# A change to a kernel

A Trainium2 kernel in Tile. Each change is traced through the code before it is run; then its result is given, and at the end why.

## The inputs

From the reference program:

~~~python
D_MODEL = 1024
BATCH = 1
SEQ = 2048
DEPTH = 1
CHUNK = 64
EXPAND = 2
E_A = EXPAND * D_MODEL // 2
E_B = EXPAND * D_MODEL // 2
A_GROUPS = 8
A_BLOCK = 128
B_GROUPS = 8
CONV_WIDTH = 31
PLE_DIM = 256
NORM_EPS = 1e-6
LN_EPS = 1e-5
N_IN = 3 * E_A + 3 * E_B + 2 * D_MODEL
SPLIT_IDX = [E_A, 2 * E_A, 3 * E_A, 3 * E_A + E_B, 3 * E_A + 2 * E_B,
             3 * E_A + 3 * E_B, 3 * E_A + 3 * E_B + D_MODEL]
kernel_name = "hybrid_gmlp_conformer_gated_trunk"
_drawn_inputs = setup_inputs
def setup_inputs(seed: int = 0) -> dict:
    key = jax.random.key(seed)
    ks = jax.random.split(key, 20)
    f32 = jnp.float32
    nrm = lambda k, shape, scale: jax.random.normal(k, shape, f32) * scale
    return {
        "x": nrm(ks[0], (BATCH, SEQ, D_MODEL), 1.0),
        "p": nrm(ks[1], (DEPTH, BATCH, SEQ, PLE_DIM), 1.0),
        "norm_g": 1.0 + nrm(ks[2], (DEPTH, D_MODEL), 0.05),
        "w_in": nrm(ks[3], (DEPTH, D_MODEL, N_IN), D_MODEL ** -0.5),
        "b_in": nrm(ks[4], (DEPTH, N_IN), 0.02),
        "a_ln_g": 1.0 + nrm(ks[5], (DEPTH, E_A), 0.05),
        "a_ln_b": nrm(ks[6], (DEPTH, E_A), 0.02),
        "a_ws": nrm(ks[7], (DEPTH, A_GROUPS, A_BLOCK, A_BLOCK), A_BLOCK ** -0.5),
        "a_bs": 1.0 + nrm(ks[8], (DEPTH, A_GROUPS, A_BLOCK), 0.1),
        "b_conv_w": nrm(ks[9], (DEPTH, CONV_WIDTH, E_B), CONV_WIDTH ** -0.5),
        "b_conv_b": nrm(ks[10], (DEPTH, E_B), 0.02),
        "b_gn_g": 1.0 + nrm(ks[11], (DEPTH, E_B), 0.05),
        "b_gn_b": nrm(ks[12], (DEPTH, E_B), 0.02),
        "w_pa": nrm(ks[13], (DEPTH, E_A, D_MODEL), E_A ** -0.5),
        "w_pb": nrm(ks[14], (DEPTH, E_B, D_MODEL), E_B ** -0.5),
        "w_out": nrm(ks[15], (DEPTH, D_MODEL, D_MODEL), D_MODEL ** -0.5),
        "ple_norm_g": 1.0 + nrm(ks[16], (DEPTH, D_MODEL), 0.05),
        "w_ple_gate": nrm(ks[17], (DEPTH, D_MODEL, D_MODEL), D_MODEL ** -0.5),
        "w_ple": nrm(ks[18], (DEPTH, PLE_DIM, D_MODEL), PLE_DIM ** -0.5),
        "final_g": 1.0 + nrm(ks[19], (D_MODEL,), 0.05),
    }
def setup_inputs(seed=0):
    import zlib
    import numpy as np
    out = dict(_drawn_inputs(seed))
    spreads = {}
    factors = {'b_in': 5.833,
     'a_ln_g': 6.916,
     'a_ln_b': 31.952,
     'a_bs': 3.316,
     'b_conv_b': 8.0,
     'b_gn_g': 5.645,
     'b_gn_b': 26.707,
     'ple_norm_g': 25.757}
    for name, (base, spread) in spreads.items():
        noise = np.random.default_rng([zlib.crc32(name.encode()), seed]).standard_normal(out[name].shape)
        drawn = base * np.exp(spread * noise) if base else spread * noise
        out[name] = __import__('jax').numpy.asarray(drawn.astype(out[name].dtype))
    for name, factor in factors.items():
        out[name] = (out[name] * factor).astype(out[name].dtype)
    return out
~~~

## The kernel

This version passes the check below.

~~~python
from contextlib import ExitStack
import concourse.bass as bass
import concourse.tile as tile
from concourse import mybir
from concourse._compat import with_exitstack
F32 = mybir.dt.float32
F32R = mybir.dt.float32r
AF = mybir.ActivationFunctionType
ALU = mybir.AluOpType
PSUM = bass.MemoryType.PSUM
P = 128
S = 2048
D = 1024
KT = D // P
TAPS = 31
HALO = TAPS - 1
PLE_K = 2
T = 512
NB = S // T
NT = T // P
RMS_EPS = 1e-6
LN_EPS = 1e-5
LATENCY, SAME = 130.0, {"dve": 60.0, "act": 60.0}
TABLE, DMA_NS, DMA_RATE = 1283.0, 2000.0, 360.0
WINDOW, GRACE, SWITCH = 1500, 50.0, 100
W = 2 * T
NS = S // W
WARM = 12
AHEAD, PACE = 12.0, (0.35, 0.35, 0.2, 0.65, 0.5)
LAG = (600, 600, 600, 600, 1000)
EARLY = 24
BUFS = {"B": 28, "c": 2, "d": 4, "w": 7, "r": 4, "s": 4, "a": 7, "n": 4}
ORDER = "G0 A0 z0 A1 G1 a0 b0 A2 z1 G2 a1 b1 A3 z2 G3 a2 b2 z3 a3 b3".split()
ORDER = [(o[0], int(o[1])) for o in ORDER]
PARTS = ("T1", "B11", "B22", "B21", "T2", "T3", "T4")
ALL = slice(0, T)
class Plan:
    def __init__(self, tc):
        self.tc = tc
        self.ops = []
        self.seen = {}
        self.rings = {}
        self.far = set()
        self.lag = 0
        self.rank = []
    def add(self, engine, ns, ins, out, *ins_, also=(), table=None):
        me, wait, tiles = len(self.ops), set(), set()
        aps = [(a, False) for a in ins_ if hasattr(a, "offset")] + [(a, True) for a in (out, *also)]
        for a, writes in aps:
            if a.space not in (bass.MemoryType.SB, PSUM) and a.name not in self.far:
                continue
            row = a.ap[0][0]
            first = a.offset % row
            last = first + sum(step * (n - 1) for step, n in a.ap[1:])
            past = self.seen.get(a.name)
            if past is None:
                past = self.seen[a.name] = []
                t = a.tensor
                self.rings.setdefault(t.tag, (t.tag_meta.bufs, []))[1].append(a.name)
            tiles.add(a.name)
            whole = a.space == PSUM
            over = [op for f, l, op, w in past if (w or writes) and (whole or (f <= last and first <= l))]
            wait.update(over)
            if writes:
                past[:] = [p for p in past if not (first <= p[0] and p[1] <= last)]
            past.append((first, last, me, writes))
        wait.discard(me)
        self.ops.append((engine, ns, ins, wait, tiles, table))
        self.rank.append(me + self.lag)
    def fix_order(self):
        ops, seq = self.ops, self.schedule()
        last = {}
        for i in seq:
            engine, many = ops[i][0], ops[i][2]
            for ins in many if isinstance(many, list) else [many]:
                if engine in last:
                    info = mybir.DependencyInfo(mybir.DependencyClass.NoSync, mybir.DependencyReason.DATA)
                    self.tc.add_manual_dep(ins.ins, last[engine], info, reason="plan")
                last[engine] = ins.ins.name
    def schedule(self):
        ops, rank = self.ops, self.rank
        n = len(ops)
        by_rank = sorted(range(n), key=lambda i: rank[i])
        users = [[] for _ in range(n)]
        left = [len(op[3]) for op in ops]
        for i, op in enumerate(ops):
            for p in op[3]:
                users[p].append(i)
        ring_of = {t: tag for tag, (_, ts) in self.rings.items() for t in ts}
        place = {t: k for _, ts in self.rings.values() for k, t in enumerate(ts)}
        uses = {}
        for op in ops:
            for t in op[4]:
                uses[t] = uses.get(t, 0) + 1
        opened = {tag: 0 for tag in self.rings}
        freed = {tag: [] for tag in self.rings}
        begun, last_use = set(), {}
        done = [0.0] * n
        cand = {e: set() for e in ("pe", "dve", "act", "dma")}
        ready = [0.0] * n
        for i in range(n):
            if not left[i]:
                cand[ops[i][0]].add(i)
        free = dict.fromkeys(cand, 0.0)
        table, order, oldest, gone = None, [], 0, [False] * n
        def slot(i):
            at = 0.0
            for t in ops[i][4]:
                if t in begun:
                    continue
                tag = ring_of[t]
                bufs = self.rings[tag][0]
                k = place[t]
                if opened[tag] != k:
                    return None
                if k >= bufs:
                    if len(freed[tag]) <= k - bufs:
                        return None
                    at = max(at, sorted(freed[tag])[k - bufs])
            return at
        while len(order) < n:
            while gone[by_rank[oldest]]:
                oldest += 1
            best = None
            for e, c in cand.items():
                picks = []
                for i in c:
                    if rank[i] > rank[by_rank[oldest]] + WINDOW:
                        continue
                    at = slot(i)
                    if at is not None:
                        picks.append((max(free[e], ready[i], at), i))
                if not picks:
                    continue
                t0 = min(picks)[0]
                near = [(t, i) for t, i in picks if t <= t0 + GRACE]
                start, i = min(near, key=lambda p: rank[p[1]] + (0 if ops[p[1]][5] in (None, table) else SWITCH))
                if best is None or start < best[0]:
                    best = (start, e, i)
            start, e, i = best
            ns = ops[i][1]
            if ops[i][5] not in (None, table) or isinstance(ops[i][2], list) and len(ops[i][2]) > 1:
                table = ops[i][5]
                ns += TABLE
            free[e] = start + ns
            done[i] = start + ns + (DMA_NS if e == "dma" else 0.0)
            cand[e].remove(i)
            gone[i] = True
            order.append(i)
            for t in ops[i][4]:
                if t not in begun:
                    begun.add(t)
                    opened[ring_of[t]] += 1
                uses[t] -= 1
                last_use[t] = max(last_use.get(t, 0.0), done[i] + LATENCY)
                if not uses[t]:
                    freed[ring_of[t]].append(last_use[t])
            for u in users[i]:
                same = ops[u][0] == e
                ready[u] = max(ready[u], done[i] + (SAME.get(e, 0.0) if same else LATENCY))
                left[u] -= 1
                if not left[u]:
                    cand[ops[u][0]].add(u)
        return order
class Sup:
    def __init__(self, s):
        self.s = s
        self.tok = slice(s * W, (s + 1) * W)
        self.at, self.raw, self.bv = {}, None, {}
        self.gu, self.sz, self.sg, self.hc = {}, {}, {}, {}
class Block:
    def __init__(self, i):
        self.i, self.s, self.h = i, i // 2, slice(i % 2 * T, i % 2 * T + T)
        self.tok = slice(i * T, (i + 1) * T)
        self.r = None
@with_exitstack
def hybrid_trunk_kernel(
    ctx, tc, x, xT, pT, w_s, w_v, w_pa, w_pa2, w_pb, w_pb2, w_out, w_pg, w_ple, wsT, bs, vecs, b_in, b_v, conv_w, consts, outT
):
    nc = tc.nc
    pe = nc.tensor
    cst = ctx.enter_context(tc.tile_pool(name="cst", bufs=1))
    sb = ctx.enter_context(tc.tile_pool(name="sb", bufs=1))
    psp = ctx.enter_context(tc.tile_pool(name="psp", bufs=1, space=PSUM))
    far = ctx.enter_context(tc.tile_pool(name="far", bufs=1, space=bass.MemoryType.DRAM))
    plan = Plan(tc)
    def tt(out, a, b, op):
        plan.add("dve", out.free_size() / 0.96 + 152, nc.vector.tensor_tensor(out, a, b, op), out, a, b)
    def stt(out, a, s, b, op0, op1):
        ins = nc.vector.scalar_tensor_tensor(out, a, s, b, op0, op1)
        plan.add("dve", out.free_size() / 0.96 + (152 if isinstance(s, float) else 211), ins, out, a, s, b)
    def ts(out, a, s0, s1, op0, op1=ALU.bypass):
        ins = nc.vector.tensor_scalar(out, a, s0, s1, op0, op1)
        plan.add("dve", out.free_size() / (0.96 if a.space == PSUM or out.free_size() < 256 else 1.92) + 170, ins, out, a, s0, s1)
    def ac(out, a, func, **kw):
        both = func == AF.Ln
        load = [nc.scalar.preload_act_table_set("natural_log_exp_and_others")] if both else []
        ins = nc.scalar.copy(out, a) if func == AF.Copy and not kw else nc.scalar.activation(out, a, func, **kw)
        table = None if func in (AF.Copy, AF.Identity, AF.Square) else AF.Ln if func == AF.Exp else func
        ns = out.free_size() / 1.2 + (163 if a.space == PSUM else 195) + 97 * sum(not isinstance(v, float) for v in kw.values())
        extra = [kw["accum_out"]] if "accum_out" in kw else []
        plan.add("act", ns, load + [ins], out, a, kw.get("bias"), kw.get("scale"), also=extra, table=table)
    def mm(out, lhsT, rhs, start, stop, **kw):
        n = rhs.free_size() / 2.4
        ns = 4 * n + 9 if rhs.dtype == F32 else n + 13.5
        plan.add("pe", ns, pe.matmul(out, lhsT=lhsT, rhs=rhs, start=start, stop=stop, **kw), out, lhsT, rhs)
    def words(a):
        return a.bitcast(F32) if a.dtype == F32R else a
    def dma(out, a):
        ns = 4 * P * out.free_size() / DMA_RATE
        plan.add("dma", ns, nc.sync.dma_start(words(out), words(a)), out, a)
    def memset(out, value):
        plan.add("dve", out.free_size() / 1.92 + 129, nc.vector.memset(out, value), out)
    def ring(tag, shape, dt=F32):
        return sb.tile([P, *shape], dt, name=tag, tag=tag, bufs=BUFS[tag])
    def work(dt=F32):
        return ring("a", [T], dt)
    class Tiles(list):
        pass
    def slots(n, dt=F32R):
        four = [[ring("B", [2, T], dt) for _ in range(n)] for _ in range(KT // 2)]
        out = []
        for i in range(n):
            out.append(Tiles(four[k // 2][i][:, k % 2, :] for k in range(KT)))
            out[i].tiles = [f[i] for f in four]
        return out
    def psum(tag="ps", bufs=6):
        return psp.tile([P, T], F32, name=tag, tag=tag, bufs=bufs)
    def dram(name, shape):
        t = far.tile([P, *shape], F32, name=name, tag=name)
        plan.far.add(t.name if hasattr(t, "name") else t[:].name)
        return t
    zero = work(F32R)
    memset(words(zero), 0.0)
    for _ in range(WARM):
        ps = psum()
        mm(ps, zero[:, :P], zero, True, True)
    eps = cst.tile([P, 2], F32, name="eps")
    memset(eps[:, 0:1], RMS_EPS)
    memset(eps[:, 1:2], LN_EPS)
    vec = cst.tile([P, 8, KT], F32, name="vec")
    g_x, g_aln, b_aln, b_cv, g_gn, b_gn, g_pl, g_fi = (vec[:, i, :] for i in range(8))
    half = cst.tile([P, 3, KT], F32, name="half")
    con = cst.tile([P, 2, P], F32, name="con")
    ident, o1024 = con[:, 0, :], con[:, 1, :]
    conr = cst.tile([P, 2, P], F32R, name="conr")
    centre, o128 = conr[:, 0, :], conr[:, 1, :]
    bi = cst.tile([P, 64], F32, name="bi")
    ws = cst.tile([P, KT, P], F32, name="ws")
    bt = cst.tile([P, KT, P], F32, name="bt")
    cw = cst.tile([P, KT, TAPS], F32, name="cw")
    shapes = {"xs": [3, 2 * NT], "bst": [2 * NT, 2, 6], "mv": [2 * NT, 2], "vs": [3, 2 * NT]}
    small = {k: cst.tile([P, *v], F32, name=k) for k, v in shapes.items()}
    def load_vectors():
        dma(vec, vecs)
    def load_constants():
        for i, g in enumerate((g_pl, g_fi)):
            ts(half[:, i, :], g, -0.5, None, ALU.mult)
        ts(half[:, 2, :], b_aln, float(D), None, ALU.mult)
        dma(con, consts[:, 0:2, :])
    def load_more_constants():
        con2 = work()[:, : 2 * P].rearrange("p (c i) -> p c i", i=P)
        dma(con2, consts[:, 2:4, :])
        ac(conr, con2, AF.Copy)
        dma(bi, b_in)
        dma(cw, conv_w)
        none = work()[:, : KT * HALO].rearrange("p (g i) -> p g i", i=HALO)
        memset(none, 0.0)
        dma(glu[:, :, :HALO], none)
    def setup_mixer():
        dma(ws, wsT)
        dma(bt, bs.partition_broadcast(P))
        memset(ws[64:128, :, 0:64], 0.0)
        for c in range(2):
            ps = psum()
            mm(ps, o1024, ws[:, 4 * c : 4 * c + 4, :], True, True)
            pv = ps.rearrange("p (g i) -> p g i", i=P)
            for j in range(4):
                g = 4 * c + j
                stt(bt[:, g, :], pv[:, j, :], half[:, 2, g : g + 1], bt[:, g, :], ALU.mult, ALU.add)
    kept_w = {}
    ple = dram("ple", [KT, S])
    part_a = dram("part_a", [KT, S])
    glu = dram("glu", [KT, HALO + S])
    far_of = [{k: dram(f"{k}{s}", [KT, W]) for k in ("V", "ya", "yb", "ga", "gb", "zb")} for s in range(NS)]
    for k in ("ya", "yb"):
        far_of[1][k + "sum"] = dram(k + "sum", [KT // 2, 4, T])
    far_of[1]["m"] = dram("m", [KT, W])
    def split(hi, lo, src):
        ac(hi, src, AF.Copy)
        tt(lo, src, words(hi), ALU.subtract)
    def load_w(w, n, keep=False, stay=False, use=True):
        shape = list(w.shape[1:])[1:]
        if stay:
            hi, lo = (ring("B", [2, T], F32R).rearrange("p c (k i) -> p (c k) i", i=P) for _ in range(2))
        else:
            hi, lo = ring("w", shape, F32R), ring("w", shape, F32R)
        kept = kept_w.get((w.name, n))
        if kept and use:
            for t, d in zip((hi, lo), kept):
                dma(t, d)
            return hi, lo
        raw = ring("r", shape)
        dma(raw, w[n])
        split(hi, lo, raw)
        if keep:
            kept = kept_w[w.name, n] = [dram(f"{w.name}_{n}{p}", shape) for p in "hl"]
            for t, d in zip((hi, lo), kept):
                dma(d, t)
        return hi, lo
    def load_units(s, w, pairs, keep=True):
        got = [[] for _ in pairs]
        if (w.name, pairs[0], 0) in kept_w:
            for i in range(7):
                for n, g in zip(pairs, got):
                    g.append(ring("w", [2, KT // 2, P], F32R))
                    dma(g[i], kept_w[w.name, n, i])
            return got
        src = []
        for n in pairs:
            raw = [ring("r", [2, T]) for _ in range(2)]
            for i in range(2):
                dma(raw[i], w[n, i].rearrange("p (c i) -> p c i", i=T))
            a21, a11, a22, a12 = raw[0][:, 0, :], raw[0][:, 1, :], raw[1][:, 0, :], raw[1][:, 1, :]
            src.append({"a21": a21, "a11": a11, "a22": a22, "a12": a12})
        def total(out, a, b):
            for q in src:
                q[out] = ring("s", [T])
                tt(q[out], q[a], q[b], ALU.add)
        total("s1", "a21", "a22")
        total("s2", "a11", "s1")
        for i, name in enumerate(("s1", "a11", "s4", "a12", "s2", "s3", "a22")):
            if name == "s4":
                total("s4", "a12", "s2")
            if name == "s3":
                total("s3", "a11", "a21")
            for n, q, g in zip(pairs, src, got):
                t = ring("w", [2, KT // 2, P], F32R)
                flat = t.rearrange("p c k i -> p c (k i)")
                split(flat[:, 0, :], flat[:, 1, :], q[name])
                g.append(t)
                if keep:
                    d = kept_w[w.name, n, i] = dram(f"{w.name}{n}_{i}", [2, KT // 2, P])
                    dma(d, t)
        return got
    def product(w, xh, xl, h=ALL):
        hi, lo = w
        ps = psum()[:, h]
        most = list(range(KT - 2))
        order = [(a, k) for k in most for a in "hm"] + [("l", k) for k in most] + [(a, k) for k in (KT - 2, KT - 1) for a in "hml"]
        for j, (a, k) in enumerate(order):
            mm(ps, (lo if a == "l" else hi)[:, k, :], (xl if a == "m" else xh)[k][:, h], j == 0, j == 3 * KT - 1)
        return ps
    def part(ps, w, x, start):
        n = KT // 2
        order = [(a, k) for k in range(n) for a in "hm"] + [("l", k) for k in range(n)]
        for j, (a, k) in enumerate(order):
            wk, xk = w[:, int(a == "l"), k, :], x[int(a == "m")][k]
            mm(ps, wk, xk, start and j == 0, j == 3 * n - 1, skip_group_check=True)
    def parts_of_unit(w, X):
        s1, a11, s4, a12, s2, s3, a22 = w
        e = psum()
        part(e, s1, X["T1"], True)
        p5 = work()
        ac(p5, e, AF.Copy, scale=-1.0)
        yield
        a = psum()
        part(a, a11, X["B11"], True)
        b = psum()
        ac(b, a, AF.Copy, scale=-1.0)
        yield
        part(e, s4, X["B22"], False)
        yield
        part(a, a12, X["B21"], False)
        yield
        part(b, s2, X["T2"], False)
        u2 = work()
        ac(u2, b, AF.Copy)
        tt(u2, e, u2, ALU.subtract)
        yield
        part(b, s3, X["T3"], False)
        tt(p5, b, p5, ALU.add)
        yield
        part(b, a22, X["T4"], False)
        return {(0, 0): a, (0, 1): u2, (1, 0): b, (1, 1): p5}
    def units(ws, X):
        todo, out = [parts_of_unit(w, X) for w in ws], {}
        while len(out) < len(ws):
            for i, u in enumerate(todo):
                try:
                    next(u)
                except StopIteration as end:
                    out[i] = end.value
        return [out[i] for i in range(len(ws))]
    def unit(w, X):
        return units([w], X)[0]
    def activated(got, func, n0):
        out = {}
        for (q, h), src in got.items():
            dst = src if src.space != PSUM else work()
            ac(dst, src, func, bias=bi[:, n0 + q : n0 + q + 1])
            out[q, h] = dst
        return out
    def rsqrt(v, e, out, h=ALL, t=None, y=None):
        if t is None:
            t, y = work()[:, h], work()[:, h]
        ac(t, v, AF.Ln, bias=eps[:, e : e + 1])
        ac(y, t, AF.Exp, scale=-0.5)
        ac(t, y, AF.Square)
        stt(t, v, (RMS_EPS, LN_EPS)[e], t, ALU.add, ALU.mult)
        stt(out, t, 3.0, y, ALU.subtract, ALU.mult)
    def rsqrt_small(v, e, out, tmp):
        ac(tmp, v, AF.Ln, bias=eps[:, e : e + 1])
        ac(out, tmp, AF.Exp, scale=-0.5)
        tt(tmp, out, out, ALU.mult)
        stt(tmp, v, (RMS_EPS, LN_EPS)[e], tmp, ALU.add, ALU.mult)
        stt(out, tmp, 3.0, out, ALU.subtract, ALU.mult)
        ts(out, out, -0.5, None, ALU.mult)
    def add_square(acc, src, first, sq):
        if first:
            ac(acc, src, AF.Square)
            return
        ac(sq, src, AF.Square)
        tt(acc, acc, sq, ALU.add)
    def p_split(i):
        b = blocks[i]
        b.ph, b.pl = (ring("d", [PLE_K, T], F32R) for _ in range(2))
        for k in range(PLE_K):
            p = work()
            dma(p, pT[:, k, b.tok])
            split(b.ph[:, k, :], b.pl[:, k, :], p)
    def st_ple(i, c, w):
        hi, lo = w
        b = blocks[i]
        for j in range(4):
            ps = psum()
            for k in range(PLE_K):
                wh, wl = hi[:, 2 * j + k, :], lo[:, 2 * j + k, :]
                mm(ps, wh, b.ph[:, k, :], k == 0, False)
                mm(ps, wh, b.pl[:, k, :], False, False)
                mm(ps, wl, b.ph[:, k, :], False, k == PLE_K - 1)
            t = work()
            ac(t, ps, AF.Copy)
            dma(ple[:, 4 * c + j, b.tok], t)
    def x_square(b, t):
        b.xs = small["xs"]
        xt = ring("r", [D])
        dma(xt, x[b.s * W + t * P : b.s * W + (t + 1) * P, :])
        ac(xt, xt, AF.Square, accum_out=b.xs[:, 0, t : t + 1])
    def x_rms(b, h):
        c = slice(h * NT, h * NT + NT)
        v, r, tmp = (b.xs[:, i, c] for i in range(3))
        ts(v, v, 1.0 / D, None, ALU.mult)
        rsqrt_small(v, 0, r, tmp)
    def x_spread(b, h):
        if h == 1:
            b.rx = ring("r", [2, T])
        ps, dg = psum(), work()
        for t in range(NT):
            r = b.xs[:, 1, h * NT + t : h * NT + t + 1]
            ts(dg[:, t * P : (t + 1) * P], ident, r, float(D), ALU.mult, ALU.mult)
        mm(ps, o1024, dg, True, True)
        ac(b.rx[:, h, :], ps, AF.Copy)
    def put(b, name, k, src):
        hi, lo = b.at[name]
        split(hi[k], lo[k], src)
    def x_raw(b, k):
        if k == 0:
            b.raw = slots(2)
        hi, lo = b.raw
        for kt in (k, 4 + k):
            xt = work()
            dma(xt, xT[:, kt, b.tok.start + T : b.tok.stop])
            ac(hi[kt], xt, AF.Copy, scale=g_x[:, kt : kt + 1])
            stt(lo[kt], xt, g_x[:, kt : kt + 1], words(hi[kt]), ALU.mult, ALU.subtract)
    def x_quarters(b, k):
        names = ("B11", "B21", "T1", "T2", "T3", "T4", "B22")
        for n in names:
            if k % 2 == 0:
                two = [ring("B", [2, T], F32R) for _ in range(2)]
                for hl, t in zip(b.at.setdefault(n, ([], [])), two):
                    hl.extend(t[:, i, :] for i in range(2))
        x1, x2 = (ring("r", [2, T]) for _ in range(2))
        for xt, kt in ((x1, k), (x2, 4 + k)):
            dma(xt, xT[:, kt, b.tok].rearrange("p (c i) -> p c i", i=T))
            stt(xt, xt, g_x[:, kt : kt + 1], b.rx, ALU.mult, ALU.mult)
        b11, b12, b21, b22 = x1[:, 0, :], x1[:, 1, :], x2[:, 0, :], x2[:, 1, :]
        put(b, "B11", k, b11)
        put(b, "B21", k, b21)
        tt(b11, b11, b12, ALU.subtract)
        put(b, "T1", k, b11)
        tt(b11, b22, b11, ALU.add)
        put(b, "T2", k, b11)
        tt(b12, b12, b22, ALU.subtract)
        put(b, "T3", k, b12)
        tt(b21, b21, b11, ALU.subtract)
        put(b, "T4", k, b21)
        put(b, "B22", k, b22)
    def st_v(b, h, j, w):
        c, kk = divmod(j, 4)
        hi, lo = w
        if kk == 0:
            b.vps, b.bst = [psum() for _ in range(NT)], small["bst"]
            if h == 1:
                b.bv[c] = ring("s", [T])
                dma(b.bv[c], b_v[c * T : (c + 1) * T].partition_broadcast(P))
        for k in range(2):
            kt = kk + 4 * k
            two = [x[kt] for x in b.raw] if h == 1 else [x[kk] for x in b.at[f"B{k + 1}1"]]
            for t in range(NT):
                hs, ls = (a[:, t * P : (t + 1) * P] for a in two)
                mm(b.vps[t], hs, hi[:, k, :], kt == 0, False)
                mm(b.vps[t], ls, hi[:, k, :], False, False)
                mm(b.vps[t], hs, lo[:, k, :], False, kt == KT - 1)
        if kk == 3:
            for t in range(NT):
                v = work()
                if h == 1:
                    r = b.xs[:, 1, h * NT + t : h * NT + t + 1]
                    stt(v, b.vps[t], r, b.bv[c], ALU.mult, ALU.add)
                else:
                    tt(v, b.vps[t], b.bv[c], ALU.add)
                ac(v, v, AF.Gelu_apprx_tanh)
                st = b.bst[:, h * NT + t, c, :]
                plan.add("dve", 682, nc.vector.bn_stats(st, v), st, v)
                dma(far_of[b.s]["V"][:, h * NT + t, c * T : (c + 1) * T], v)
    def v_rms(b):
        b.mv = mv = small["mv"]
        b.vs = s = small["vs"]
        for t in range(2 * NT):
            plan.add("dve", 80, nc.vector.bn_aggr(mv[:, t, :], b.bst[:, t]), mv[:, t, :], b.bst[:, t])
        ts(s[:, 0, :], mv[:, :, 1], 1.0, None, ALU.mult)
        rsqrt_small(s[:, 0, :], 1, s[:, 1, :], s[:, 2, :])
        stt(s[:, 2, :], mv[:, :, 0], -1.0, s[:, 1, :], ALU.mult, ALU.mult)
    def v_group(b, g):
        v = ring("r", [2 * NT, P])
        dma(v, far_of[b.s]["V"][:, :, g * P : (g + 1) * P])
        for t in range(2 * NT):
            ac(v[:, t, :], v[:, t, :], AF.Identity, scale=b.vs[:, 1, t : t + 1], bias=b.vs[:, 2, t : t + 1])
        return v
    def put_y(y, b, name, g, h):
        dma(far_of[b.s][name][:, g, h * T : (h + 1) * T], y)
    def st_u(b, j, w):
        b.gu[j] = activated(unit(w, b.at), AF.Gelu_apprx_tanh, 2 * j)
    def st_za(b, j, w):
        vs = [v_group(b, 2 * j + q) for q in range(2)]
        sz = activated(unit(w, b.at), AF.Silu, 16 + 2 * j)
        gu = b.gu.pop(j)
        for (q, h), z in sz.items():
            g = 2 * j + q
            pm = psum()
            for t in range(NT):
                mm(pm[:, t * P : (t + 1) * P], vs[q][:, h * NT + t, :], ws[:, g, :], t == 0, True, skip_group_check=True)
            u = gu[q, h]
            tt(z, z, u, ALU.mult)
            y3, p3 = (a.rearrange("p (t i) -> p t i", i=P) for a in (u, pm))
            stt(y3, p3, g_aln[:, g : g + 1], bt[:, g : g + 1, :].broadcast_to([P, NT, P]), ALU.mult, ALU.add)
            tt(u, u, z, ALU.mult)
            put_y(u, b, "ya", g, h)
    def st_keep(b, j, w, func, n0, name):
        keep_unit(b, j, unit(w, b.at), func, n0, name)
    def keep_unit(b, j, got, func, n0, name):
        for (q, h), t in activated(got, func, n0 + 2 * j).items():
            dma(far_of[b.s][name][:, 2 * j + q, h * T : (h + 1) * T], t)
        done.add((name, b.s, j))
    def st_gate(b, j, w):
        b.sg[j] = activated(unit(w, b.at), AF.Sigmoid, 32 + 2 * j)
    def st_ab(b, j, w):
        got, sg = unit(w, b.at), b.sg.pop(j)
        for (q, h), src in got.items():
            g = 2 * j + q
            t = sg[q, h]
            stt(t, src, bi[:, 24 + g : 25 + g], t, ALU.add, ALU.mult)
            at = HALO + b.s * W + h * T
            dma(glu[:, g, at : at + T], t)
        for q in range(2):
            conv(b, 2 * j + q)
    behind = []
    done = {None}
    def more(n=10**6):
        for i in range(n):
            if not behind or behind[0][1] not in done:
                return i
            behind.pop(0)[0]()
        return n
    def conv(b, g):
        a, hcs = [], []
        def load():
            hc = ring("c", [HALO + W])
            hcs.append(hc)
            dma(hc, glu[:, g, b.s * W : b.s * W + W + HALO])
        def tap(j):
            def go():
                plan.lag = LAG[pace.now]
                if j == 0:
                    a.extend(ring("d", [W]) for _ in range(2))
                src, dst, s = hcs[0][:, j : j + W], a[j % 2], cw[:, g, j : j + 1]
                if j == 0:
                    ac(dst, src, AF.Identity, bias=b_cv[:, g : g + 1], scale=s)
                elif j == 1:
                    ac(dst, src, AF.Copy, scale=s)
                else:
                    stt(dst, src, s, dst, ALU.mult, ALU.add)
                plan.lag = 0
            return go
        def mean():
            tt(a[0], a[0], a[1], ALU.add)
        def centred(h):
            c, sq = (t[:, h * T : (h + 1) * T] for t in a)
            hi, lo = ring("n", [T], F32R), ring("n", [T], F32R)
            split(hi, lo, c)
            xc = centred.xc = psum("pq", 2)
            mm(xc, centre, hi, True, False)
            mm(xc, centre, lo, False, True)
            ac(sq, xc, AF.Square)
            hi, lo = ring("n", [T], F32R), ring("n", [T], F32R)
            split(hi, lo, sq)
            var = centred.var = psum("pq", 2)
            mm(var, o128, hi, True, False)
            mm(var, o128, lo, False, True)
        def sums():
            plan.lag = LAG[pace.now]
            y_sums(b, "yb", g - KT // 2)
            plan.lag = 0
        def finish_b(h):
            y, t = (t[:, h * T : (h + 1) * T] for t in a)
            rsqrt(centred.var, 1, y, t=t, y=y)
            stt(y, centred.xc, -0.5, y, ALU.mult, ALU.mult)
            ac(y, y, AF.Silu, bias=b_gn[:, g : g + 1], scale=g_gn[:, g : g + 1])
            z = ring("n", [T])
            dma(z, far_of[b.s]["zb"][:, g, h * T : (h + 1) * T])
            tt(z, y, z, ALU.mult)
            put_y(z, b, "yb", g, h)
        behind.insert(max(0, len(behind) - EARLY), (load, None))
        behind.extend([(f, None) for f in [tap(j) for j in range(TAPS)] + [mean]])
        for h in range(2):
            behind.extend([(lambda h=h: centred(h), None), (lambda h=h: finish_b(h), ("zb", b.s, g // 2))])
        if b.s and g >= KT // 2:
            behind.append((sums, None))
    def y_sums(b, name, k):
        x1, x2 = (ring("r" if name == "ya" else "d", [2, T]) for _ in range(2))
        for t, kt in ((x1, k), (x2, 4 + k)):
            dma(t, far_of[b.s][name][:, kt, :].rearrange("p (c i) -> p c i", i=T))
        b11, b12, b21, b22 = x1[:, 0, :], x1[:, 1, :], x2[:, 0, :], x2[:, 1, :]
        tt(b11, b11, b12, ALU.subtract)
        tt(b12, b12, b22, ALU.subtract)
        tt(b22, b22, b11, ALU.add)
        tt(b21, b21, b22, ALU.subtract)
        for i, t in enumerate((x1, x2)):
            dma(far_of[b.s][name + "sum"][:, k, 2 * i : 2 * i + 2, :], t)
    def split_load(hi, lo, src):
        t = ring("d", [2, T])
        dma(t, src)
        split(hi, lo, t)
    def y_part(b, name, part):
        b.y = {} if not hasattr(b, "y") else b.y
        sums = {"T1": 0, "T3": 1, "T4": 2, "T2": 3}
        for k in (0, 2):
            if part in sums:
                src = far_of[b.s][name + "sum"][:, k : k + 2, sums[part], :]
            else:
                kt, h = 4 * (part[1] == "2") + k, T * (part[2] == "2")
                src = far_of[b.s][name][:, kt : kt + 2, h : h + T]
            two = [ring("B", [2, T], F32R) for _ in range(2)]
            split_load(*two, src)
            for hl, t in zip(b.y.setdefault((name, part), ([], [])), two):
                hl.extend(t[:, i, :] for i in range(2))
    def y_parts(b, name):
        for p in PARTS:
            y_part(b, name, p)
    def found(b, name):
        return {p: b.y[name, p] for p in PARTS}
    def gate_tile(b, name, n):
        t = work()
        dma(t, far_of[b.s][name][:, n, b.h])
        return t
    def y_load(b, name):
        b.y = {} if not hasattr(b, "y") else b.y
        b.y[name] = hi, lo = slots(2)
        for k in range(KT):
            t = work()
            dma(t, far_of[b.s][name][:, k, b.h])
            split(hi[k], lo[k], t)
    def st_pa(b, n, w):
        t = gate_tile(b, "ga", n)
        tt(t, product(w, *b.y["ya"]), t, ALU.mult)
        dma(part_a[:, n, b.tok], t)
    def st_pa2(b, js, ws):
        for j, got in zip(js, units(ws, found(b, "ya"))):
            for (q, h), src in got.items():
                n, i = 2 * j + q, blocks[2 * b.s + h]
                t = gate_tile(i, "ga", n)
                tt(t, src, t, ALU.mult)
                dma(part_a[:, n, i.tok], t)
    def m_load(b):
        b.mh, b.ml = slots(2)
        for k in (0, 2, 4):
            split_load(b.mh.tiles[k // 2], b.ml.tiles[k // 2], far_of[b.s]["m"][:, k : k + 2, b.h])
    def st_pb(b, n, w):
        if n == 0:
            b.mh, b.ml = slots(2)
        t, m = gate_tile(b, "gb", n), work()
        dma(m, part_a[:, n, b.tok])
        tt(t, product(w, *b.y["yb"]), t, ALU.mult)
        tt(t, m, t, ALU.add)
        split(b.mh[n], b.ml[n], t)
    def st_pb2(b, js, ws):
        for j, got in zip(js, units(ws, found(b, "yb"))):
            for q, h in ((0, 1), (1, 1), (0, 0), (1, 0)):
                src, n, i = got[q, h], 2 * j + q, blocks[2 * b.s + h]
                t, m = gate_tile(i, "gb", n), work()
                dma(m, part_a[:, n, i.tok])
                tt(t, src, t, ALU.mult)
                tt(t, m, t, ALU.add)
                if n < 6:
                    dma(far_of[b.s]["m"][:, n, i.h], t)
                else:
                    split(i.mh[n], i.ml[n], t)
    def st_out(b, n, w, h=ALL, first=None):
        first = n == 0 if first is None else first
        xt = work()[:, h]
        dma(xt, xT[:, n, b.i * T + h.start : b.i * T + h.stop])
        if first and h.start == 0:
            (b.X,) = slots(1, F32)
            b.xnh, b.xnl = slots(2)
            b.ss, b.r = ring("s", [T]), None
        x1 = b.X[n][:, h]
        tt(x1, product(w, b.mh, b.ml, h), xt, ALU.add)
        add_square(b.ss[:, h], x1, first, xt)
    def rms(b, h=ALL, bank=("ps", 6)):
        if b.r is None:
            b.r = ring("s", [T])
        ps = psum(*bank)[:, h]
        mm(ps, o1024, b.ss[:, h], True, True)
        rsqrt(ps, 0, b.r[:, h], h)
    def x1_norm(b, k, h=ALL):
        t = work()[:, h]
        stt(t, b.X[k][:, h], half[:, 0, k : k + 1], b.r[:, h], ALU.mult, ALU.mult)
        split(b.xnh[k][:, h], b.xnl[k][:, h], t)
    def st_pgate(b, n, w, h=ALL, p=None):
        first = n == 0
        if p is None:
            p = work()
            dma(p, ple[:, n, b.tok])
        s = work()[:, h]
        ac(s, product(w, b.xnh, b.xnl, h), AF.Sigmoid)
        x2 = b.X[n][:, h]
        tt(s, s, p, ALU.mult)
        tt(x2, x2, s, ALU.add)
        add_square(b.ss[:, h], x2, first, s)
    def finish(b, k, h=ALL):
        o = b.X[k][:, h]
        stt(o, o, half[:, 1, k : k + 1], b.r[:, h], ALU.mult, ALU.mult)
        if k % 2:
            dma(outT[:, k - 1 : k + 1, b.i * T + h.start : b.i * T + h.stop], b.X.tiles[k // 2][:, :, h])
    blocks = [Block(i) for i in range(NB)]
    sups = [Sup(s) for s in range(NS)]
    seq = []
    def do(f, *a):
        seq.append((0.0, None, lambda w: f(*a)))
    def std(w, n, f, *a):
        b = a[0]
        late = w in (w_out, w_pg)
        keep, use = late and b.i == 0, not (late and b.s)
        seq.append((5.5, lambda: load_w(w, n, keep, use=use), lambda got: f(*a, got)))
    def two(b, n0, j, f, *more):
        seq.append((19.1, lambda: load_units(b.s, w_s, [n0 // 2 + j])[0], lambda got: f(b, j, got, *more)))
    def pair(load, run):
        seq.append((19.1, load, run))
        seq.append((19.1, None, lambda w: None))
    def mix(products, rest):
        n = len(products) - 2
        for j, p in enumerate(products):
            std(*p)
            for r in rest[max(0, j - 1) * len(rest) // n : j * len(rest) // n]:
                do(*r)
    def v_items(b, h):
        return [(w_v, j, st_v, b, h, j) for j in range(8)]
    def ple_of(i, c, w):
        if w:
            ple_w[c] = w
        st_ple(i, c, ple_w[c])
    ple_w = {}
    def front(b, first, then):
        def G(j):
            two(b, 32, j, st_gate)
            two(b, 24, j, st_ab)
        def A(j):
            two(b, 0, j, st_u)
            two(b, 16, j, st_za)
        def zb(j):
            two(b, 40, j, st_keep, AF.Silu, 40, "zb")
        def ga(j):
            two(b, 48, j, st_keep, AF.Sigmoid, 48, "ga")
        def gb(j):
            two(b, 56, j, st_keep, AF.Sigmoid, 56, "gb")
        square = [(x_square, b, t) for t in range(2 * NT)]
        rms, spread = ([(f, b, h) for h in range(2)] for f in (x_rms, x_spread))
        quarters = [(x_quarters, b, k) for k in range(4)]
        if first:
            beside = [square[4:6], square[6:], rms[1:], [], square[:2] + spread[1:], square[2:4], rms[:1] + [(p_split, 0)], [(p_split, 1)]]
            for j, v in enumerate(v_items(b, 1)):
                if j < 4:
                    do(x_raw, b, j)
                if j == 1:
                    do(load_constants)
                std(*v)
                for e in beside[j]:
                    do(*e)
            do(load_more_constants)
            for j in range(2 * NB):
                i, c = divmod(j, 2)
                seq.append((5.5, (lambda c=c: load_w(w_ple, c)) if i == 0 else None, lambda got, i=i, c=c: ple_of(i, c, got)))
                if j == 0:
                    do(*spread[0])
                if c:
                    do(*quarters[i])
                    if i + 2 < NB:
                        do(p_split, i + 2)
            for j in range(8):
                seq.append((5.5, lambda j=j: load_w(w_v, j, True), lambda got, j=j: st_v(b, 0, j, got)))
            do(setup_mixer)
        else:
            for j, v in enumerate(v_items(b, 1)):
                std(*v)
                if j == 0:
                    do(*spread[0])
                if j >= 4:
                    do(*quarters[j - 4])
            mix(v_items(b, 0), [])
        do(v_rms, b)
        if not first:
            do(pace, 3)
        for f, j in ORDER:
            if (f, j) == ORDER[-1]:
                do(*then)
            dict(G=G, A=A, z=zb, a=ga, b=gb)[f](j)
            if not first and (f, j) in (("z", 1), ("z", 2)):
                do(y_sums, b, "ya", 2 * j - 2)
                do(y_sums, b, "ya", 2 * j - 1)
    def part_a_of(s, rest):
        both = blocks[2 * s : 2 * s + 2]
        for j in range(KT):
            us = 11.0
            seq.append((us, lambda j=j: load_w(w_pa, j), lambda got, j=j: [st_pa(i, j, got) for i in both]))
            for r in rest[j * len(rest) // KT : (j + 1) * len(rest) // KT]:
                do(*r)
    def part_a_of2(b, rest0, rest1):
        for js, rest in (([0, 1], rest0), ([2, 3], rest1)):
            for r in rest:
                do(*r)
            if js[0] == 0:
                pair(lambda js=js: load_units(b.s, w_pa2, js, False), lambda ws, js=js: st_pa2(b, js, ws))
            else:
                pair(lambda js=js: load_units(b.s, w_pa2, js, False), lambda ws, js=js: st_pa2(b, js, ws))
    def back(s, then):
        b, i1, i0 = sups[s], *blocks[2 * s : 2 * s + 2]
        if s == 0:
            i0, i1 = i1, i0
            for n in range(KT):
                std(w_pb, n, st_pb, i0, n)
                if n == 4:
                    do(y_load, i1, "yb")
            for n in range(KT):
                std(w_pb, n, st_pb, i1, n)
        else:
            pair(lambda: load_units(s, w_pb2, [0, 1], False), lambda ws: st_pb2(b, [0, 1], ws))
            for j in (2, 3):
                if j == 3:
                    do(m_load, i0)
                    do(m_load, i1)
                seq.append((19.1, lambda j=j: load_units(s, w_pb2, [j], False), lambda ws, j=j: st_pb2(b, [j], ws)))
        for n in range(KT):
            std(w_out, n, st_out, i0, n)
        mix([(w_out, n, st_out, i1, n) for n in range(KT)], [(rms, i0)] + [(x1_norm, i0, k) for k in range(KT)])
        mix([(w_pg, n, st_pgate, i0, n) for n in range(KT)], [(rms, i1)] + [(x1_norm, i1, k) for k in range(KT)])
        rest = [(rms, i0)] + [(finish, i0, k) for k in range(KT)]
        if then:
            mix([(w_pg, n, st_pgate, i1, n) for n in range(KT)], then[:3] + rest + then[3:4])
            return [(rms, i1, ALL, ("pq", 2))] + [(finish, i1, k) for k in range(KT)] + then[4:]
        held = {}
        def last(n, h):
            def run(w):
                held[n] = w or held[n]
                if n % 2 == 0 and w:
                    held["p"] = ring("d", [2, T])
                    dma(held["p"], ple[:, n : n + 2, i1.tok])
                p = held.setdefault((n, "p"), held["p"][:, n % 2, :])
                st_pgate(i1, n, held[n], h, p[:, h])
            return run
        halves = [slice(0, T // 2), slice(T // 2, T)]
        for n in range(KT):
            seq.append((2.9, lambda n=n: load_w(w_pg, n, stay=n < 6, use=False), last(n, halves[0])))
            if n == 2:
                do(rms, i0)
        rest = [(finish, i0, k) for k in range(KT)]
        rest[4:4] = [(rms, i1, halves[0])]
        for n in range(KT):
            seq.append((2.9, None, last(n, halves[1])))
            for r in rest[n * len(rest) // KT : (n + 1) * len(rest) // KT]:
                do(*r)
        do(rms, i1, halves[1])
        for h in halves:
            for k in range(KT):
                do(finish, i1, k, h)
    def y_both(s, name):
        for i in blocks[2 * s : 2 * s + 2]:
            y_load(i, name)
    def pace(i):
        pace.now = i
    pace(0)
    do(load_vectors)
    front(sups[0], True, (y_both, 0, "ya"))
    b = sups[1]
    early = [(x_square, b, t) for t in (4, 5, 6, 7)] + [(x_rms, b, 1)] + [(x_raw, b, k) for k in range(4)]
    do(pace, 1)
    part_a_of(0, early + [(x_square, b, t) for t in range(4)] + [(x_rms, b, 0), (x_spread, b, 1)])
    do(pace, 2)
    front(sups[1], False, (y_load, blocks[0], "yb"))
    do(pace, 4)
    rest = back(0, [(y_part, sups[1], "ya", p) for p in PARTS])
    part_a_of2(sups[1], rest, [(lambda: more(),), (y_parts, sups[1], "yb")])
    back(1, [])
    got, ahead, at = {}, 0, 0.0
    due = 0.0
    for j, (us, load, run) in enumerate(seq):
        while ahead < len(seq) and (ahead <= j or at < (AHEAD if j > 12 else 6.0)):
            n, ld, _ = seq[ahead]
            if callable(ld):
                got[ahead] = ld()
            elif ld == "same":
                got[ahead] = next(got[k] for k in range(ahead - 1, -1, -1) if k in got)
            at += n
            ahead += 1
        run(got.get(j))
        at -= us
        due += us * PACE[pace.now]
        due -= more(int(due))
        if not behind:
            due = 0.0
    plan.fix_order()
def kernel(**inputs):
    import numpy as np
    import concourse.bacc as bacc
    from concourse.bass_utils import run_bass_kernel_spmd
    def arr(name):
        return np.asarray(inputs[name])
    def wtiles(w):
        k, n = w.shape
        return w.reshape(k // P, P, n // P, P).transpose(2, 1, 0, 3)
    def cols(v):
        return v.reshape(-1, P).T
    x = arr("x")[0]
    p = arr("p")[0, 0]
    w_in = arr("w_in")[0]
    names = ["norm_g", "a_ln_g", "a_ln_b", "b_conv_b", "b_gn_g", "b_gn_b", "ple_norm_g"]
    eye = np.eye(P, dtype=np.float32)
    one = np.ones((P, P), np.float32)
    def pairs(w):
        n = w.shape[1] // P // 2
        w = w.reshape(2, 4, P, n, 2, P).transpose(3, 0, 2, 4, 1, 5)[:, :, :, ::-1]
        return w.reshape(n, 2, P, D)
    arrays = {
        "x": x,
        "xT": x.reshape(S, KT, P).transpose(2, 1, 0),
        "pT": p.reshape(S, PLE_K, P).transpose(2, 1, 0),
        "w_s": pairs(w_in),
        "w_v": w_in[:, D : 2 * D].reshape(2, 4, P, 2, 512).transpose(3, 1, 2, 0, 4).reshape(8, P, 2, 512),
        "w_pa": wtiles(arr("w_pa")[0]),
        "w_pa2": pairs(arr("w_pa")[0]),
        "w_pb": wtiles(arr("w_pb")[0]),
        "w_pb2": pairs(arr("w_pb")[0]),
        "w_out": wtiles(arr("w_out")[0]),
        "w_pg": wtiles(arr("w_ple_gate")[0]),
        "w_ple": arr("w_ple")[0].reshape(2, P, 2, 4, P).transpose(2, 1, 3, 0, 4).reshape(2, P, 8, P),
        "wsT": arr("a_ws")[0].transpose(2, 0, 1),
        "bs": arr("a_bs")[0],
        "vecs": np.stack([cols(arr(n)[0]) for n in names] + [cols(arr("final_g"))], axis=1),
        "b_in": cols(arr("b_in")[0]),
        "b_v": arr("b_in")[0, D : 2 * D],
        "conv_w": arr("b_conv_w")[0].reshape(TAPS, KT, P).transpose(2, 1, 0),
        "consts": np.stack([eye, one / D, eye - one / P, one / P], axis=1),
    }
    arrays = {k: np.ascontiguousarray(v) for k, v in arrays.items()}
    nc = bacc.Bacc("TRN2", target_bir_lowering=False, num_devices=1, dynamic_dma_scratch_size=1024)
    args = [
        nc.dram_tensor(k, v.shape, mybir.dt.from_np(v.dtype), kind="ExternalInput").ap() for k, v in arrays.items()
    ]
    args.append(nc.dram_tensor("outT", (P, KT, S), F32, kind="ExternalOutput").ap())
    with tile.TileContext(nc) as tc:
        hybrid_trunk_kernel(tc, *args)
    r = run_bass_kernel_spmd(nc, [arrays], core_ids=[0])
    return r.results[0]["outT"].transpose(2, 1, 0).reshape(1, S, D)
~~~

## The check

Each version is built for the chip and then run in the instruction-level simulator with its race detector on. The run must end, and the outputs must be finite and agree with the reference within bounds. A version can fail by a data race, a semaphore race, a deadlock, NaN or inf, wrong values, a read of memory that it has not written, or a refusal by the build. The simulator fills memory that was never written with NaN and refuses most reads of bytes that still belong to an earlier tile. Tile gives a tile its slot at its first write; tiles of one tag take their slots in the order in which the code first writes them, while other ready work may be reordered; a deadlock over slots is found when the kernel is built.

## Change 1, to the kernel above

~~~diff
--- before.py
+++ after.py
@@ -455,7 +455,7 @@
     def x_spread(b, h):
         if h == 1:
             b.rx = ring("r", [2, T])
-        ps, dg = psum(), work()
+        ps, dg = psum("pq", 2), work()
         for t in range(NT):
             r = b.xs[:, 1, h * NT + t : h * NT + t + 1]
             ts(dg[:, t * P : (t + 1) * P], ident, r, float(D), ALU.mult, ALU.mult)
@@ -480,7 +480,10 @@
                 two = [ring("B", [2, T], F32R) for _ in range(2)]
                 for hl, t in zip(b.at.setdefault(n, ([], [])), two):
                     hl.extend(t[:, i, :] for i in range(2))
-        x1, x2 = (ring("r", [2, T]) for _ in range(2))
+        if b.s == 0 and k % 2:
+            x1, x2 = (ring("c", [HALO + W])[:, :W].rearrange("p (c i) -> p c i", i=T) for _ in range(2))
+        else:
+            x1, x2 = (ring("r", [2, T]) for _ in range(2))
         for xt, kt in ((x1, k), (x2, 4 + k)):
             dma(xt, xT[:, kt, b.tok].rearrange("p (c i) -> p c i", i=T))
             stt(xt, xt, g_x[:, kt : kt + 1], b.rx, ALU.mult, ALU.mult)
@@ -798,7 +801,7 @@
         rms, spread = ([(f, b, h) for h in range(2)] for f in (x_rms, x_spread))
         quarters = [(x_quarters, b, k) for k in range(4)]
         if first:
-            beside = [square[4:6], square[6:], rms[1:], [], square[:2] + spread[1:], square[2:4], rms[:1] + [(p_split, 0)], [(p_split, 1)]]
+            beside = [[], square[4:6], square[6:] + rms[1:], [], square[:2] + spread[1:], square[2:4], rms[:1] + [(p_split, 0)], [(p_split, 1)]]
             for j, v in enumerate(v_items(b, 1)):
                 if j < 4:
                     do(x_raw, b, j)
@@ -811,7 +814,7 @@
             for j in range(2 * NB):
                 i, c = divmod(j, 2)
                 seq.append((5.5, (lambda c=c: load_w(w_ple, c)) if i == 0 else None, lambda got, i=i, c=c: ple_of(i, c, got)))
-                if j == 0:
+                if j == 2:
                     do(*spread[0])
                 if c:
                     do(*quarters[i])
@@ -924,7 +927,7 @@
     got, ahead, at = {}, 0, 0.0
     due = 0.0
     for j, (us, load, run) in enumerate(seq):
-        while ahead < len(seq) and (ahead <= j or at < (AHEAD if j > 12 else 6.0)):
+        while ahead < len(seq) and (ahead <= j or at < (AHEAD if j > 12 else 5.0)):
             n, ld, _ = seq[ahead]
             if callable(ld):
                 got[ahead] = ld()
~~~

### Trace

1. The hunks, in order.
 - `x_spread`: its PSUM tile moves from tag `ps` (6 banks) to tag `pq` (2 banks).
 - `x_quarters`: for `b.s == 0` and odd `k`, `x1, x2` come from tag `c` (2 slots of `[HALO + W]` = 1054 fp32, viewed as `[2, 512]`) instead of tag `r` (4 slots).
 - `beside`: squares 4..5, squares 6..7 and `rms[1:]` move one or two products later.
 - The `w_ple` loop of `front`: `do(*spread[0])` moves from `j == 0` to `j == 2`.
 - The final loop: the early look-ahead bound goes from 6.0 to 5.0 for `j <= 12`.

2. PSUM tag. Does `psum("pq", 2)` fit? The banks are 6 of `ps` and 2 of `pq`, 8 in total, and `conv` already opens `pq` with `bufs` 2. No bank is added. The matmul `mm(ps, o1024, dg, True, True)` writes 512 fp32, which is exactly one 2 KiB bank, with start set.

3. Can the `pq` slot close a cycle? In the first front no conv has been queued yet, since `conv` is first reached from `st_ab`. For `sups[1]`, `x_spread` can fall between `centred(h)` and `finish_b(h)`, where `xc` and `var` hold both banks. The spread matmul then waits for the reads in `finish_b`. Those reads need `a`'s halves (tag `d`, already open). None of them needs `dg` or the spread's bank. `schedule()` models this too: `slot(i)` returns `None` until `freed[tag]` is long enough, so the sequence it computes puts the spread's matmul after the reads in `finish_b` that free a bank. The gate `("zb", 0, ...)` is already in `done` by then. No cycle shows.

4. Tag `c`. The `[:, :W].rearrange(...)` view gives `[P, 2, 512]`, the same shape as the `r` tiles. `k = 1` opens slots 0 and 1. `k = 3` opens the third and fourth tiles, which wait for the last reads of the `k = 1` pair, all in the `k = 1` call. The first `hc` of `conv` is written after the `G0` stage. Every byte read through `x1` or `x2` is first written by `dma(xt, ...)`, over all 1024 columns. The 30 unused columns are not read. The tag's slot size is already 1054 words, so no space is added.

5. `beside`, run by hand.
 - j=0: nothing beside.
 - j=1: squares 4, 5.
 - j=2: squares 6, 7, then `x_rms(b, 1)`, which reads `xs` columns 4..7, all now written.
 - j=3: `st_v(b, 1, 3)` reads `b.xs[:, 1, h * NT + t]` at `kk == 3`, columns 4..7. `x_rms(b, 1)` was traced just after product 2, so they exist.
 - j=4: squares 0, 1 and `x_spread(b, 1)`. `con` was loaded by `load_constants` at j=1.
 - j=5: squares 2, 3.
 - j=6: `x_rms(b, 0)` over columns 0..3, all written.
 The reshuffle leaves each producer ahead of its reader.

6. Look-ahead bound. With products of 5.5 each, the early loop now stops after one load where it took two. `ahead <= j` still forces the load of index `j` before `run(got.get(j))`. So `got` is filled in time and only the distance changes.

7. The moved spread. `spread` is `[(x_spread, b, 0), (x_spread, b, 1)]`, so `spread[0]` is `h = 0`. Its effect is `ac(b.rx[:, h, :], ps, AF.Copy)`, the write of `b.rx[:, 0, :]`. The loop is `for j in range(2 * NB)` with `i, c = divmod(j, 2)`, and `if c: do(*quarters[i])`. By hand, with the changed test:
 - j=0: (i, c) = (0, 0). The `w_ple` product only.
 - j=1: (0, 1). The product, then `x_quarters(b, 0)`, then `p_split(2)`.
 - j=2: (1, 0). The product, then `x_spread(b, 0)`.
 - j=3: (1, 1). `x_quarters(b, 1)`, and so on to j=7 with `x_quarters(b, 3)`.
 Before the change, j=0 ended with `x_spread(b, 0)`, ahead of `quarters[0]`.

8. Does `x_quarters(b, 0)` need the low half of `rx`? It runs `stt(xt, xt, g_x[:, kt : kt + 1], b.rx, ALU.mult, ALU.mult)` with the whole `b.rx`, shape `[P, 2, 512]`. `b.rx` was created in `x_spread(b, 1)` at `beside[4]`, and only `[:, 1, :]` has been written. Columns 0..511 of that tile have no writer before the read, in either the `kt = 0` or the `kt = 4` instruction.

9. Could another writer or the scheduler rescue it? The only writes to `b.rx` are the two `ac(b.rx[:, h, :], ...)` calls. In `Plan.add`, the stt takes a wait on the `h = 1` write. The later `h = 0` write finds the stt as an overlapping earlier reader and waits for it. Tile likewise tracks the pair as write after read, so no legal reordering puts the write first. The order is therefore consistent and acyclic, which gives neither a race nor a deadlock, and the read comes first on every schedule.

10. What do those bytes hold? `b.rx` is a tag `r` tile in a ring of 4. Before it came the raw `w_v` tiles and the `[D]` tiles of `x_square`, each 1024 fp32 per partition, so its slot was used before. The first write (half 1) gave `b.rx` the slot, but bytes 0..2047 per partition still hold the earlier tile's contents. The simulator refuses such a read.

11. Is the tile legal at build time? The slot is taken at the `h = 1` write, so the build has an address for `b.rx`. The stt operands are all SBUF fp32 with legal shapes. The printed code has no build check that would catch the missing half first. For `sups[1]`, `do(*spread[0])` after the first product still precedes `quarters` at `j >= 4`, so that super-block is sound.

12. Weighing. The `pq` and `c` moves, the `beside` shuffle and the shorter look-ahead hold up. The spread move makes `x_quarters(sups[0], 0)` read `b.rx[:, 0, :]` before its only writer, certain on every schedule and early in the run. The forecast is a refused read of unwritten or stale bytes in the first `stt` of `x_quarters`, ahead of any NaN or wrong value at the output.

Verdict before the run: it reads memory that it has not written, or goes out of bounds (chance of passing: 2 in 100).

### Result

The version read memory that it had not written, or went out of bounds.

~~~text
RuntimeError: Attempt to read data for sbuf tensor r_396 (id: 72) accessed memory that's potentially conflicting with
  - r_390 (line 215, id: 70)
~~~

## Trying a fix

Step 8 found it: `r_396` is likely `b.rx`, and `r_390`, to which line 215 belongs, an earlier tag `r` tile. The repair must trace `x_spread(b, 0)` before `quarters[0]`; `j == 1` does so and keeps the spread later than originally.

~~~diff
--- before.py
+++ after.py
@@ -815,5 +815,5 @@
                 i, c = divmod(j, 2)
                 seq.append((5.5, (lambda c=c: load_w(w_ple, c)) if i == 0 else None, lambda got, i=i, c=c: ple_of(i, c, got)))
-                if j == 2:
+                if j == 1:
                     do(*spread[0])
                 if c:
~~~

At `j == 1` the spread is queued before `if c:` queues `quarters[0]`, so both halves of `b.rx` have a writer before the first `stt`. No tile or slot is added. What remains is what the first fault hid: the two `c` slots shared with `conv`, and the `pq` bank that the second super-block's spread takes between `centred` and `finish_b`. Neither shows a cycle, so a pass is likely. Chance of passing: 87 in 100.

The patched version passed the check.

The run confirms that `x_spread(b, 0)` before `quarters[0]` is enough for the check; the patched version was not run on a chip. That `r_396` is `b.rx` stays likely, not shown. The patch cures the fault: the half is now written before its read. It gives up one of the two trips of delay. The other hunks were run only together, not one by one. `sups[1]` already had the right order.

## Why change 1 failed

The deciding rule is the check's stated one: most reads of bytes that still belong to an earlier tile are refused, and this one was. Before the change, `if j == 0` put the write of the low half of `b.rx` ahead of every `x_quarters` call.

A chip would be harmed too (not run): by the code, the `B11` and `B21` tiles for k = 0, and the sums made from them, would be scaled by stale data.

The trace in hindsight. The forecast was right. Steps 7 and 8 decided it, and step 10 foresaw a refusal over an earlier tile's bytes.

Step 1 is false: "squares 4..5, squares 6..7 and `rms[1:]` move one or two products later". The squares move by exactly one product, from indices 0 and 1 to 1 and 2, and `rms[1:]` stays at index 2. Step 5 used the right positions.

The `pq`, `c`, `beside` and look-ahead edits stand in the patched version, which passed, so together they are settled for the simulator.

To carry over. When a call that fills one part of a tile is moved, list in program order (by trip in an unrolled loop) the writers of every part and the first read of each part, and check that each part is written before it is read.
